# A change to a kernel

A Trainium2 kernel in raw Bass. Each change is traced through the code before it is run; then its result is given, and at the end why.

## The inputs

From the reference program:

~~~python
D_MODEL = 1024
BATCH = 1
SEQ = 512
DEPTH = 1
MEM_LEN = 256
MLA_HEADS = 8
QK_NOPE = 64
QK_ROPE = 32
V_HEAD = 64
Q_LORA = 256
KV_LORA = 256
ROPE_THETA = 10000.0
Q_BLOCK = 128
S5_GROUP_CH = 16
S5_WIDTH = 512
S5_GROUPS = S5_WIDTH // S5_GROUP_CH
S5_STATE = 64
DT_MIN = 1e-3
DT_MAX = 1e-1
XATTN_HEADS = 4
XATTN_HEAD_DIM = 128
N_EXPERTS = 64
TOP_K = 8
N_EXPERT_GROUPS = 8
TOPK_GROUPS = 4
EXPERT_FF = 256
SHARED_FF = 256
ROUTED_SCALE = 2.5
MOE_BLOCK = 128
LN_EPS = 1e-5
RMS_EPS = 1e-6
DEEPNORM_ALPHA = (2.0 * DEPTH) ** 0.25
DEEPNORM_BETA = (8.0 * DEPTH) ** -0.25
IN_SIZES = (Q_LORA, KV_LORA, QK_ROPE, S5_WIDTH, D_MODEL, D_MODEL)
IN_WIDTH = sum(IN_SIZES)
IN_OFFSETS = tuple(int(v) for v in np.cumsum(IN_SIZES)[:-1])
_first_inputs = first_inputs
_narrow_inputs = first_inputs
D_MIX = D_MODEL
D_A = D_MIX // 2
D_B = D_MIX - D_A
HEAD_DIM = 64
H_A = D_A // HEAD_DIM
H_B = D_B // HEAD_DIM
N_KV = 2
GQA = H_B // N_KV
D_KV = N_KV * HEAD_DIM
CHUNK = 128
N_GATES = 3
def setup_inputs(seed=0):
    out = dict(first_inputs(seed))
    for name, value in second_inputs(seed + 1).items():
        if name != "x":
            out[name + "_2"] = value
    return out
def setup_inputs(seed=0):
    import zlib
    import numpy as np
    out = dict(_drawn_inputs(seed))
    spreads = {}
    factors = {}
    for name, (base, spread) in spreads.items():
        noise = np.random.default_rng([zlib.crc32(name.encode()), seed]).standard_normal(out[name].shape)
        drawn = base * np.exp(spread * noise) if base else spread * noise
        out[name] = __import__('jax').numpy.asarray(drawn.astype(out[name].dtype))
    for name, factor in factors.items():
        out[name] = (out[name] * factor).astype(out[name].dtype)
    return out
~~~

## The kernel

This version passes the check below. Parts that the changes do not touch are left out, as marked.

~~~python
from contextlib import ExitStack
import numpy as np
import concourse.bass as bass
from concourse import mybir
F32 = mybir.dt.float32
I32 = mybir.dt.int32
U32 = mybir.dt.uint32
ALU = mybir.AluOpType
ACT = mybir.ActivationFunctionType
AX = mybir.AxisListType.X
P = 128
T = 512
NT = T // P
D = 1024
KD = D // P
# ... lines 16 to 19 left out
NST = NG * NS // P
# ... lines 21 to 30 left out
FT = 22
# ... lines 32 to 40 left out
RING = 12
PW_ = 1024
COLS = {}
def _cols():
    at = 0
    for name, n in (("q_norm_g", 2), ("kv_norm_g", 2), ("mem_g", 8), ("mem_b", 8), ("s5_d", 4),
                    ("norm_mix", 8), ("out_a", 4), ("out_b", 4), ("norm_ffn", 8), ("a_re", 16),
# ... lines 48 to 54 left out
NORM = {"hq": 0, "mem": 4, "ln1": 6, "ln2": 10, "h2": 14, "h4": 18, "final": 22}
def _requests():
# ... lines 57 to 59 left out
            r.append((n % 8, 1))
            n += 1
    r += [(8, 4), (12, 4), (8, 4)]
    for k in (4, 4):
        for _ in range(k):
            r.append((n % 8, 1))
            n += 1
# ... lines 67 to 73 stand in the diff
        self.n, self.read, self.by, self.where, self.before = {}, {}, {}, {}, {}
        count = {"act": 0, "dve": 0}
        last = {}
        at = 0
        turn = {}
        last_s5 = max(k for k, tile in enumerate(order) if tile[0] == "s5y")
        for k, (name, i, by) in enumerate(order):
            key = (name, i)
            assert key not in self.n, key
            self.n[key] = k + 1
            count[by] += 1
            self.read[key] = count[by]
            self.by[key] = by
            if name in OWN_BANKS:
                pool = OWN_BANKS[name]
                bank = pool[turn.get(name, 0) % len(pool)]
                turn[name] = turn.get(name, 0) + 1
            else:
                bank = at % (banks if k > last_s5 else banks - 1)
                at += 1
            self.where[key] = bank
            self.before[key] = last.get(bank)
            last[bank] = key
        self.total = len(order)
        self.order = order
    def last_before(self, name, bank):
        n = self.n[name, 0]
        return [(w, i) for w, i, _ in self.order[:n - 1] if self.where[w, i] == bank][-1]
    def full(self, name, i):
        return self.n[name, i]
    def done(self, name, i):
        return self.read[name, i]
ATT_IN = {2: 9, 5: 10}
ATT_OUT = {0: 6, 1: 7, 2: 8, 5: 9, 8: 10}
def psum_order():
    o = []
    add = lambda name, i, by: o.append((name, i, by))
# ... lines 111 to 220 left out
    for m in range(4):
        add("s2", m, "dve")
    for w in range(NW + 2):
        if 1 <= w <= NW:
            add("pt2", 5 * (w - 1), "dve")
        if w < NW:
            for m in range(4, 6):
                add("s2", 8 * w + m, "dve")
        if 1 <= w <= NW:
            add("pt2", 5 * (w - 1) + 1, "act")
            add("pt2", 5 * (w - 1) + 2, "dve")
        if w < NW:
            for m in range(6, 8):
                add("s2", 8 * w + m, "dve")
        if 1 <= w <= NW:
            add("pt2", 5 * (w - 1) + 3, "act")
        if w + 1 < NW:
            for m in range(2):
                add("s2", 8 * (w + 1) + m, "dve")
        if w >= 2 and w % 2 == 1:
            add("o2", (w - 3) // 2, "act")
        if 1 <= w <= NW:
            add("pt2", 5 * (w - 1) + 4, "act")
        if w + 1 < NW:
# ... lines 245 to 254 stand in the diff
    return o
G_UNITS = 3 * KD // 2
Z_UNITS = 3
F0 = G_UNITS + Z_UNITS
def panel_plan():
    p = [("u", i, ("u", i)) for i in range(4)]
# ... lines 261 to 280 left out
    for what, c0, z in (("zq", 0, 0), ("kc", 0, None), ("zq", 2, 1), ("ksw", 0, 2), ("kc", 1, None)):
# ... lines 282 to 382 left out
    at = 0
# ... lines 384 to 392 left out
        at, n = COLS[name]
# ... lines 394 to 439 left out
def build(nc, a, out, scratch):
    plan = Plan(psum_order(), 8)
    with ExitStack() as ctx:
        def sb(name, n, dt=F32):
            return ctx.enter_context(nc.sbuf_tensor(name, [P, n], dt))
        def sem(name):
            return ctx.enter_context(nc.semaphore(name))
        bank = [ctx.enter_context(nc.psum_tensor(f"bank{i}", [P, 512], F32)) for i in range(8)]
        def tile(name, i):
            return bank[plan.where[name, i]]
# ... lines 450 to 454 left out
        ring = sb("ring", RING * PW_)
# ... lines 456 to 463 left out
        def col(name, i):
            at, _ = COLS[name]
            return cols[:, at + i:at + i + 1]
# ... lines 467 to 469 left out
        def fm(slab, k, at=0):
            return slab[:, at + k * T:at + (k + 1) * T]
        def tm(slab, t):
            return slab[:, t * D:(t + 1) * D]
# ... lines 474 to 513 left out
        memT = slab6
# ... lines 515 to 597 left out
        x4, h4, h4T = slab4, slab3, slab1
# ... lines 599 to 601 left out
        b11, b12 = [blocks(h4T[:, 0:2048])[:, :, 256 * j:256 * j + 256] for j in range(2)]
        b21, b22 = [blocks(h4T[:, 2048:4096])[:, :, 256 * j:256 * j + 256] for j in range(2)]
        tb1, tb2, tb3, tb4 = [blocks(work[:, 1024 * i:1024 * i + 1024]) for i in range(4)]
        def sums(n, i):
            at = 2048 * (n % 2) + 512 * (i - 1)
            return s5x[:, at:at + 512]
        def kept(n, i):
            at = 4096 + 1024 * (n % 2) + 256 * i
            return work[:, at:at + 256]
        def unit_out(n):
            j = n // 2
            if n % 2 == 0:
                return slab8[:, 1024 * (j % 2):1024 * (j % 2) + 1024]
            home, at = (slab2, j) if j < 4 else (slab3, j - 4) if j < 8 else (slab6, j - 8) if j < 10 else (slab7, 0)
            return home[:, 1024 * at:1024 * at + 1024]
# ... lines 617 to 624 stand in the diff
            return [x[:, at[i]:at[i] + kn * T].rearrange("p (k n) -> p k n", k=kn)[:, :, 256 * j:256 * j + 256]
                    for i in range(2) for j in range(2)]
        xb, yb = g_blocks(xT, (0, 2048), 4), g_blocks(yT, (0, 1024), 2)
        xt = [slab4[:, 1024 * i:1024 * i + 1024].rearrange("p (k n) -> p k n", k=4) for i in range(4)]
        yt = [slab7[:, 512 * i:512 * i + 512].rearrange("p (k n) -> p k n", k=2) for i in range(4)]
        zb = g_blocks(h2T, (0, 2048), 4)
        zt = [work[:, 1024 * i + 1024:1024 * i + 2048].rearrange("p (k n) -> p k n", k=4) for i in range(4)]
        z_out = [slab6[:, 0:1024], slab6[:, 1024:2048], slab8[:, 0:1024]]
        def z_panels(z):
            return [panel_at["ksw" if z == 2 else "zq", 2 * (z % 2) + i] for i in range(2)]
        def z_weights(z):
            return [ring[:, slot(n) * PW_ + 512 * j:slot(n) * PW_ + 512 * j + 512] for n in z_panels(z) for j in range(2)]
# ... lines 637 to 686 left out
        act_evac = sem("act_evac")
        dve_evac = sem("dve_evac")
        landed = [sem(f"landed{i}") for i in range(RING)]
# ... lines 690 to 692 left out
        var_ready, rstd_ready = sem("var_ready"), sem("rstd_ready")
        sumsq_ready = sem("sumsq_ready")
        norm_ready = sem("norm_ready")
# ... lines 696 to 726 left out
        unit_part, unit_kept, unit_read = sem("unit_part"), sem("unit_kept"), sem("unit_read")
        sums_ready, t_ready, gate_ready, actf_ready = sem("sums_ready"), sem("t_ready"), sem("gate_ready"), sem("actf_ready")
# ... lines 729 to 732 left out
        def slot(n):
            return (n if n < N1 else n - N1 + 4) % RING
        def uses(n):
            if n < N1:
                return n // RING + 1
            before = len([m for m in range(N1) if m % RING == slot(n)])
            return before + (n - N1) // RING + 1
        panel_at = {(w, i): n for n, (w, i, _) in enumerate(PANELS)}
        def panel(what, i):
            n = panel_at[what, i]
            return ring[:, slot(n) * PW_:(slot(n) + 1) * PW_]
        block = ctx.enter_context(nc.Block())
        @block.sync
        def _(sp):
            def load_panel(n):
                if n >= RING:
                    if n < N1:
                        key = PANELS[n - RING][2]
                        if key[0] == "unit":
                            sp.wait_ge(unit_part, 7 * key[1] + 7)
                        else:
                            sp.wait_ge(psum_full, plan.full(*key))
# ... lines 755 to 761 stand in the diff
                        else:
                            sp.wait_ge(psum_full, plan.full(*key))
                sp.dma_start(ring[:, slot(n) * PW_:(slot(n) + 1) * PW_], a["stream"][n]).then_inc(landed[slot(n)], 16)
            load_panel(0)
            for j in range(2):
                sp.dma_start(xT[:, 2048 * j:2048 * (j + 1)], a["x_fm"][:, 2048 * j:2048 * (j + 1)]).then_inc(in_x[j], 16)
# ... lines 768 to 776 left out
            def panels_done(s0, s1):
                sp.wait_ge(psum_full, max(plan.full(*PANELS[n][2]) for n in range(N1 - RING, N1) if s0 <= slot(n) < s1))
# ... lines 779 to 784 left out
            shared = [slot(n) for n in range(N1 - 4, N1)]
# ... lines 786 to 790 left out
            for t in range(NT):
# ... lines 792 to 795 left out
                sp.dma_start(scratch["x2"][t * P:(t + 1) * P, :], tm(x2, t)).then_inc(x2_stored, 16)
# ... lines 797 to 849 left out
            for t in range(NT):
                sp.wait_ge(norm_ready, NORM["final"] + t + 1)
                sp.dma_start(out[t * P:(t + 1) * P, :], tm(outb, t)).then_inc(out_stored, 16)
# ... lines 853 to 856 left out
        def _(pe):
            closed = [0]
            def free(name, i):
                key = plan.before[name, i]
                if key:
                    pe.wait_ge(act_evac if plan.by[key] == "act" else dve_evac, plan.done(*key))
# ... lines 863 to 866 left out
            def evac(name, i):
                pe.wait_ge(act_evac if plan.by[name, i] == "act" else dve_evac, plan.done(name, i))
            def need(what, i):
                n = panel_at[what, i]
                pe.wait_ge(landed[slot(n)], 16 * uses(n))
# ... lines 872 to 880 left out
            def turn(name, i, blocks, parts=P):
                free(name, i)
                for j, x in enumerate(blocks):
                    mm = nc.tensor.transpose(tile(name, i)[0:parts, j * P:(j + 1) * P], x, ident)
                close(mm, name, i)
# ... lines 886 to 897 left out
                dst = tile("s5y", i // 4)[r, :]
# ... lines 899 to 908 left out
                        tile("s2", 8 * w + m)[:, 0:(q + 1) * P])
# ... lines 910 to 919 left out
                dst = tile("o2", i)
# ... lines 921 to 1028 left out
            def g_product(n, p, w, x, kn):
                i = PART[p]
                if n in (0, G_UNITS):
                    key = plan.last_before("memT" if n == 0 else "kc", i)
# ... lines 1033 to 1315 left out
            for z, c in ((0, None), (None, 0), (1, None), (2, None), (None, 1)):
# ... lines 1317 to 1319 left out
                else:
                    for n in z_panels(z):
                        pe.wait_ge(landed[slot(n)], 16 * uses(n))
                    g_unit(G_UNITS + z, 4, z_weights(z), lambda i: z_sums(z, i), zb, zt, 8)
            pe.wait_ge(unit_kept, F0)
            pe.wait_ge(unit_read, 7 * F0)
# ... lines 1326 to 1413 left out
                        nsa_scores(w + 1, m)
            evac("o2", 3)
            pe.wait_ge(squares_ready, 2)
            free("sb", 0)
            for t in range(NT):
                for c in (0, 3):
# ... lines 1420 to 1425 stand in the diff
                    for k in range(4):
# ... lines 1427 to 1467 stand in the diff
                    free("fd", i)
                mm = nc.tensor.matmul(tile("fd", i)[:, :], x, w, start=(k == 0), stop=(k == KH - 1))
                if k == KH - 1:
                    close(mm, "fd", i)
                return mm
            def plain_steps(k):
                need("fd", 2 * k)
                w = panel("fd", 2 * k)
                for t in range(2):
                    if k == 0 and t == 0:
                        pe.wait_ge(unit_read, 7 * (F0 + UNITS) - 7)
                    elif k == 0:
                        pe.wait_ge(unit_kept, F0 + UNITS)
                    down_step("p1", t, k, a_block(0, 0, k, t), w[:, 0:512])
                if k == 0:
                    pe.wait_ge(unit_read, 7 * (F0 + UNITS) - 5)
                for t in range(2):
                    down_step("p2", t, k, a_block(0, 1, k, t), w[:, 512:1024])
            def sum_steps(k):
                if k == 0:
                    pe.wait_ge(unit_read, 7 * (F0 + UNITS))
                for p, x, w, n in (("p6", s2_at(k), t2_at(k), 4), ("p7", s3_at(k), t3_at(k), 6)):
                    pe.wait_ge(sums_ready, 4 * (F0 + UNITS) + 8 * k + n)
# ... lines 1491 to 1502 left out
            pe.wait_ge(sums_ready, 4 * (F0 + UNITS) + 8 * KH)
# ... lines 1504 to 1516 left out
        def _(act):
            def full(name, i):
                act.wait_ge(psum_full, plan.full(name, i))
            def copy(name, i, dst, src, scale=1.0):
                full(name, i)
                nc.scalar.activation(dst, src, ACT.Copy, scale=scale).then_inc(act_evac, 1)
            def s5_tables(i):
# ... lines 1524 to 1531 left out
                nc.scalar.activation(c, c, ACT.Sin, scale=-SIN_SCALE, bias=half_pi).then_inc(s5_tab, 1)
            astep = [0]
            def exp(name, n, m, dst, width, freed):
# ... lines 1535 to 1537 left out
                nc.scalar.activation(dst, tile(name, n)[:, 0:width], ACT.Exp, bias=nmax[:, m % 4:m % 4 + 1],
                                     accum_out=rsum[:, m % 4:m % 4 + 1]).then_inc(act_evac, 1)
# ... lines 1540 to 1550 left out
            nc.scalar.activation(sth, phi, ACT.Sin, scale=SIN_SCALE).then_inc(s5_c, 1)
            nc.scalar.activation(absf, phi, ACT.Abs).then_inc(act_step, 1)
            act.wait_ge(act_step, 1)
            nc.scalar.activation(cth, absf, ACT.Sin, scale=-SIN_SCALE, bias=half_pi).then_inc(s5_c, 1)
            astep[0] = 1
            act.wait_ge(rope_arg, 2)
            nc.scalar.activation(rope_q[:, :], rope_q[:, :], ACT.Sin, scale=col("sign", 0)).then_inc(rope_tab, 1)
            nc.scalar.activation(rope_k, rope_k, ACT.Sin, scale=col("sign", 1)).then_inc(rope_tab, 1)
# ... lines 1559 to 1561 left out
            for t in range(NT):
                copy("hqkv", t, hq[:, t, :], tile("hqkv", t)[:, :])
                act.wait_ge(act_evac, plan.done("hqkv", t))
# ... lines 1565 to 1646 left out
                        i = nc.scalar.activation(memT[:, k * 256:(k + 1) * 256], tile("memT", c)[:, 256 * j:256 * j + 256],
                                                 ACT.Identity, scale=col("mem_g", k), bias=col("mem_b", k))
# ... lines 1649 to 1769 left out
            def square(t):
# ... lines 1771 to 1774 left out
                nc.scalar.activation(junk[t], tm(x3, t), ACT.Square, accum_out=sumsq[:, t:t + 1]).then_inc(squared, 1)
            def scaled(t):
                act.wait_ge(rstd_ready, H2_ROOT[t])
                at = REQUESTS[H2_ROOT[t] - 1][0]
                nc.scalar.activation(tm(hid2, t), tm(x3, t), ACT.Copy, scale=rstd[:, at:at + 1]).then_inc(norm_ready, 1)
            def tile_turned(t):
                for h in range(2):
# ... lines 1782 to 1786 left out
                    i.then_inc(act_evac, 1)
            def uv_out(i):
                full("uv", i)
                nc.scalar.activation((ug, vg)[i % 2][:, i // 2, :], tile("uv", i)[:, :], ACT.Gelu_apprx_tanh).then_inc(act_evac, 1)
# ... lines 1791 to 1796 left out
            for t in range(NT):
# ... lines 1798 to 1804 left out
                if t == 1:
                    act.wait_ge(norm_ready, NORM["h2"] + 4)
                    act.dma_start(gb[:, 0:512], a["rows"][7:8, 0:512].broadcast_to([P, 512])).then_inc(in_ln, 16)
                    act.dma_start(gb[:, D:2 * D], a["rows"][6:7, :].broadcast_to([P, D])).then_inc(in_ln, 16)
            act.wait_ge(act_evac, plan.done("uv", 7))
# ... lines 1810 to 1812 left out
            for z in range(Z_UNITS):
                n = G_UNITS + z
                act.wait_ge(unit_part, 7 * n + 1)
                if z == 2:
                    act.wait_ge(unit_read, 7 * n - 7)
                nc.scalar.activation(z_kept(z, 0), bank[PART["p1"]][:, 0:256], ACT.Copy).then_inc(unit_kept, 1)
                if z < 2:
                    act.wait_ge(unit_read, 7 * n + 7)
                    nc.scalar.activation(z_out[z], z_out[z], ACT.Copy, scale=64 ** -0.5).then_inc(gate_ready, 1)
            for t in range(NT):
                full("vs", t)
                nc.scalar.activation(vsw[:, t, :], tile("vs", t)[:, 0:256], ACT.Copy)
                nc.scalar.activation(gates[:, t, :], tile("vs", t)[:, 256:280], ACT.Copy).then_inc(act_evac, 1)
            act.wait_ge(cmp_ready, 1)
            nc.scalar.activation(gates, gates, ACT.Sigmoid).then_inc(act_ready, 1)
            for c in range(4):
                full("ck", c)
                dst = (h1k, h1v)[c // 2][:, c % 2, :].rearrange("p (j n) -> p j n", j=2)[:, :, 0:NC_]
                nc.scalar.activation(dst, tile("ck", c)[:, 0:62].rearrange("p (j n) -> p j n", j=2),
                                     ACT.Gelu_apprx_tanh).then_inc(act_evac, 1)
            act.wait_ge(dve_evac, plan.done("sv", 7))
# ... lines 1834 to 1839 left out
            i.then_inc(act_evac, 1)
# ... lines 1841 to 1847 left out
            def nsa_exp(w, m):
                q, j = m // 2, m % 2
                at = 8 * (w % 2) + m
                act.wait_ge(dve_evac, plan.done("s2", 8 * w + m))
# ... lines 1852 to 1854 left out
            def nsa_turned(w, m):
                full("pt2", 5 * w + m)
                if w >= 2:
                    if w % 2 == 0:
                        act.wait_ge(values_done, w // 2)
                    else:
                        full("o2", (w - 2) // 2)
                nc.scalar.activation(nsa_pT(w, 512 * m, 512 * m + 512), tile("pt2", 5 * w + m)[:, :], ACT.Copy).then_inc(act_evac, 1)
            for w in range(NW + 2):
# ... lines 1864 to 1874 left out
                    for m in range(6, 8):
                        nsa_exp(w, m)
                if w >= 2 and w % 2 == 1:
                    i = (w - 3) // 2
                    full("o2", i)
                    nc.scalar.activation(fm(bsq, i), tile("o2", i)[:, :], ACT.Square).then_inc(bsq_ready, 1)
# ... lines 1881 to 1895 stand in the diff
                copy("fd", t, p1_kept[t], tile("fd", t)[:, :])
        @block.vector
        def _(dve):
            step = [0]
            asked = [0]
            def mark(ins):
                step[0] += 1
                ins.then_inc(dve_step, 1)
                return step[0]
            def link(ins):
                dve.wait_ge(dve_step, mark(ins))
            def full(name, i):
                dve.wait_ge(psum_full, plan.full(name, i))
            def ts(out_, in_, s1, s2, op0, op1=ALU.bypass):
                return nc.vector.tensor_scalar(out_, in_, s1, s2, op0, op1)
            def tt(out_, x, y, op):
                return nc.vector.tensor_tensor(out_, x, y, op)
            def stt(out_, x, s, y, op0, op1):
                return nc.vector.scalar_tensor_tensor(out_, x, s, y, op0, op1)
            def copy(name, i, dst, src):
                full(name, i)
                nc.vector.tensor_copy(dst, src).then_inc(dve_evac, 1)
# ... lines 1918 to 1935 left out
            for b, dst in ((0, rope_q[:, :]), (1, rope_k)):
# ... lines 1937 to 1945 left out
                ts(dst, krope, -PI_LIM, None, ALU.max).then_inc(rope_arg, 1)
                dve.wait_ge(rope_arg, b + 1)
            def s5_turns(i):
# ... lines 1949 to 1954 left out
                ts(s5f, s5f, -0.5, 0.5, ALU.max, ALU.min).then_inc(s5_frac, 1)
            def s5_core(i):
# ... lines 1957 to 1969 left out
                dve.wait_ge(dve_evac, plan.done("s5i", i))
# ... lines 1971 to 1975 left out
            def s5_y(j):
                full("s5y", j)
                stt(fm(yT, j), fm(uT, j), col("s5_d", j), tile("s5y", j)[:, :], ALU.mult, ALU.add).then_inc(dve_evac, 1)
                dve.wait_ge(dve_evac, plan.done("s5y", j))
                nc.vector.tensor_copy(tiny[:, 2:3], tiny[:, 0:1]).then_inc(y_ready, 1)
            def root(src, scale, eps):
                at, w = REQUESTS[asked[0]]
                asked[0] += 1
                ts(var[:, at:at + w], src, scale, eps, ALU.mult, ALU.add).then_inc(var_ready, 1)
# ... lines 1985 to 1989 left out
            def layer_norm(x, k, affine, dst=None):
                r, n = pending[k]
                dve.wait_ge(rstd_ready, n)
# ... lines 1993 to 2000 left out
            pending = {}
# ... lines 2002 to 2032 left out
            p0, p1, p2 = [u.rearrange("p (i n) -> p i n", i=NST) for u in (s5wr, s5wi, s5zr[0])]
# ... lines 2034 to 2109 left out
            def add_parts(n, x, kept_at, bank_of):
                p1, u2, u3, u4 = [kept_at(i) for i in range(4)]
                def add(dst, p, y, part=None):
                    dve.wait_ge(unit_part, 7 * n + PART[p] + 1)
                    if part:
                        dve.wait_ge(unit_read, 7 * n + part)
                    tt(dst, bank_of(p), y, ALU.add).then_inc(unit_read, 1)
                dve.wait_ge(unit_kept, n + 1)
                add(x[:, 0:256], "p2", p1)
                add(u2, "p6", p1)
                add(u4, "p5", u2, part=2)
                add(u3, "p7", u2)
                add(x[:, 768:1024], "p5", u3, part=4)
                add(x[:, 256:512], "p3", u4)
                add(x[:, 512:768], "p4", u3)
            def token_block(i, out_, x, y):
                if i > 0:
                    dve.wait_ge(t_ready, i)
                tt(out_, x, y, ALU.subtract).then_inc(t_ready, 1)
            def four_sums(n, at, a11, a12, a21, a22, between=()):
                for s_, (i, x, y, op) in enumerate(((1, a21, a22, ALU.add), (2, at(1), a11, ALU.subtract),
                                                    (3, a11, a21, ALU.subtract), (4, a12, at(2), ALU.subtract))):
                    if between:
                        token_block(*between[s_])
                    if i in (2, 4):
                        dve.wait_ge(sums_ready, 4 * n + i // 2)
                    tt(at(i), x, y, op).then_inc(sums_ready, 1)
            def blocks_of(t0, h, t):
                h11, h12, h21, h22 = h
                return ((t0, t[0], h12, h11), (t0 + 1, t[1], h22, t[0]), (t0 + 2, t[2], h22, h12), (t0 + 3, t[3], h21, t[1]))
# ... lines 2140 to 2285 left out
            n, done = pick(0, score), []
# ... lines 2287 to 2446 left out
                s = tile("kc", c)
# ... lines 2448 to 2459 left out
            dve.wait_ge(act_evac, plan.done("hT2", 7))
# ... lines 2461 to 2468 left out
            dve.wait_ge(unit_read, 7 * F0)
            dve.wait_ge(sumsq_ready, 8 + NT)
            rv, n = root(sumsq[:, 0:4], 1.0 / 512, 1e-6)
            dve.wait_ge(rstd_ready, n)
# ... lines 2473 to 2477 left out
            dve.wait_ge(act_evac, plan.done("vs", 3))
# ... lines 2479 to 2486 left out
            for qt in range(NT):
# ... lines 2488 to 2491 left out
                dve.wait_ge(dve_evac, plan.done("sc", qt))
# ... lines 2493 to 2506 left out
            dve.wait_ge(rstd_ready, n)
            for i in range(8):
# ... lines 2509 to 2511 left out
                stt(tm(x4, t)[:, h_], tile("woa", i)[:, :], ra[:, t:t + 1], tm(x3, t)[:, h_], ALU.mult, ALU.add).then_inc(dve_evac, 1)
# ... lines 2513 to 2523 left out
                nc.vector.tensor_tensor_reduce(nsa_p(w, j, q), tile("s2", 8 * w + m)[:, 0:width], mask4[:, 4 * P - width:4 * P],
                                               -1.0, 3.0e38, ALU.add, ALU.min, nsa_min[:, at:at + 1]).then_inc(dve_evac, 1)
# ... lines 2526 to 2533 left out
            def nsa_scale(w, m):
                at = 8 * (w % 2) + m
                x = nsa_p(w, m % 2, m // 2)
                ts(x, x, nsa_fac[:, at:at + 1], None, ALU.mult).then_inc(scaled_dve, 1)
            def nsa_turned(w, m):
                full("pt2", 5 * w + m)
                if w >= 2:
                    if w % 2 == 0:
                        dve.wait_ge(values_done, w // 2)
                    else:
                        full("o2", (w - 2) // 2)
                nc.vector.tensor_copy(nsa_pT(w, 512 * m, 512 * m + 512), tile("pt2", 5 * w + m)[:, :]).then_inc(dve_evac, 1)
# ... lines 2546 to 2560 left out
                    nsa_turned(w - 1, 2)
                if w < NW:
                    for m in range(6, 8):
                        nsa_mask(w, m)
                    link(nsa_factor(w, 0))
                    for m in range(4):
                        nsa_scale(w, m)
# ... lines 2568 to 2573 stand in the diff
                for half in range(2):
                    i = 2 * t + half
                    full("wob", i)
                    x = tm(x4, t)[:, half * 512:half * 512 + 512]
# ... lines 2578 to 2616 stand in the diff
            dve.wait_ge(actf_ready, KH)
            def down_sums(k):
                for h in range(2):
                    at = panel_at["fd", 2 * k + h]
                    dve.wait_ge(landed[slot(at)], 16 * uses(at))
                if k >= 2:
                    dve.wait_ge(ffn_used, k - 1)
                left, right = panel("fd", 2 * k), panel("fd", 2 * k + 1)
                w11, w21, w12, w22 = left[:, 0:512], left[:, 512:1024], right[:, 0:512], right[:, 512:1024]
                a11, a12, a21, a22 = [actf[2 * k + j][:, 256 * i:256 * i + 256] for i in range(2) for j in range(2)]
                done = 4 * (F0 + UNITS) + 8 * k
                tt(s1_at(k), a21, a22, ALU.add).then_inc(sums_ready, 1)
                tt(t1_at(k), w12, w11, ALU.subtract).then_inc(sums_ready, 1)
                dve.wait_ge(sums_ready, done + 1)
                tt(s2_at(k), s1_at(k), a11, ALU.subtract).then_inc(sums_ready, 1)
                dve.wait_ge(sums_ready, done + 2)
                tt(t2_at(k), w22, t1_at(k), ALU.subtract).then_inc(sums_ready, 1)
                tt(s3_at(k), a11, a21, ALU.subtract).then_inc(sums_ready, 1)
                tt(t3_at(k), w22, w12, ALU.subtract).then_inc(sums_ready, 1)
                dve.wait_ge(sums_ready, done + 3)
                tt(s4_at(k), a12, s2_at(k), ALU.subtract).then_inc(sums_ready, 1)
                dve.wait_ge(sums_ready, done + 4)
                tt(t4_at(k), w21, t2_at(k), ALU.subtract).then_inc(sums_ready, 1)
            for k in range(KH):
                down_sums(k)
            def x_block(i, j, t):
                return tm(x4, 2 * i + t)[:, 512 * j:512 * j + 512]
            def part(p, t):
                i = 2 * DOWN_PARTS.index(p) + t
                full("fd", i)
                return tile("fd", i)[:, :]
            def read(p, t):
                dve.wait_ge(dve_evac, plan.done("fd", 2 * DOWN_PARTS.index(p) + t))
            for t in range(2):
# ... lines 2651 to 2653 left out
                dve.wait_ge(act_evac, plan.done("fd", t))
                read("p2", t)
                tt(x, x, p1_kept[t], ALU.add).then_inc(unit_read, 1)
            for t in range(2):
                tt(u2_kept[t], part("p6", t), p1_kept[t], ALU.add).then_inc(dve_evac, 1)
                read("p6", t)
                x = x_block(0, 1, t)
                tt(x, x, u2_kept[t], ALU.add).then_inc(unit_read, 1)
            for t in range(2):
                tt(u3_kept[t], part("p7", t), u2_kept[t], ALU.add).then_inc(dve_evac, 1)
                read("p7", t)
                for j in range(2):
                    x = x_block(1, j, t)
                    tt(x, x, u3_kept[t], ALU.add).then_inc(unit_read, 1)
            dve.wait_ge(unit_read, 7 * (F0 + UNITS) + 8)
# ... lines 2669 to 2674 left out
            def finish_tile(t):
                r, n = pending[4 + t]
                dve.wait_ge(rstd_ready, n)
                stt(tm(outb, t), tm(x4, t), r, gb[:, D:2 * D], ALU.mult, ALU.mult).then_inc(norm_ready, 1)
# ... lines 2679 to 2690 left out
        def _(pool):
            answered = [0]
            def answer(k=1):
                for _ in range(k):
# ... lines 2695 to 2697 left out
                    nc.gpsimd.tensor_tensor(rstd[:, at:at + w], var[:, at:at + w], minus_half[:, 0:w], ALU.pow).then_inc(rstd_ready, 1)
            psteps = [0]
            def link(ins):
                psteps[0] += 1
                ins.then_inc(pool_step, 1)
# ... lines 2703 to 2709 left out
            def s5_rotate(i):
# ... lines 2711 to 2713 left out
                if i >= 2:
                    j = i - 2
                    if j % 4 == 3:
                        pool.wait_ge(psum_full, plan.full("s5y", j // 4))
# ... lines 2718 to 2889 left out
~~~

## The check

Each version is built for the chip and then run in the instruction-level simulator with its race detector on. The run must end, and the outputs must be finite and agree with the reference within bounds. A version can fail by a data race, a semaphore race, a deadlock, NaN or inf, wrong values, a read of memory that it has not written, or a refusal by the build. The simulator fills memory that was never written with NaN and refuses most reads of bytes that still belong to an earlier tile. The race detector takes semaphore waits and drains, with what follows from them, as order. Queue order serves between TensorE's matmuls and transposes, except in the row-tile case below; on another engine it does not order a compute instruction's write after an earlier compute instruction's read, whatever the distance. It also counts as data races, when nothing orders them, two engines on one PSUM bank and 32-partition quadrant, reads included; two matmuls from different row tiles of one tiling mode into one bank and quadrant; and two Pool instructions in which different Q7 cores both read or both write the same 16 partitions, the cores being counted from each operand's start partition. A wait on an engine's compute instruction covers its earlier compute instructions. Most reads of SBUF or PSUM bytes last written under another tensor's name are refused, padding included.

## Change 1, to the kernel above

~~~diff
--- before.py
+++ after.py
@@ -67,7 +67,8 @@
     return r
 REQUESTS = _requests()
 H2_ROOT = [14, 16, 18, 19]
-OWN_BANKS = {"kc": (7,), "memT": (7,), "s5y": (7,), "s2": (0, 1, 2, 3), "pt2": (4, 5), "o2": (6, 7), "fd": (2, 3, 4, 6, 5, 7, 0, 1)}
+OWN_BANKS = {"kc": (7,), "memT": (7,), "s5y": (7,), "s2": (0, 1, 2, 3), "pt2": (4, 5), "o2": (6, 7), "fd": (6, 7, 0, 2, 1, 3, 4, 5),
+             "wob": (0, 1, 2, 3, 4, 5, 6, 7), "h4T": (0, 1, 2, 3)}
 DOWN_PARTS = ("p1", "p2", "p6", "p7", "p5", "p3", "p4")
 class Plan:
     def __init__(self, order, banks):
@@ -245,10 +246,14 @@
             for m in range(2, 4):
                 add("s2", 8 * (w + 1) + m, "dve")
     add("sb", 0, "dve")
-    for i in range(8):
+    for i in range(6):
         add("wob", i, "dve")
-    for c in range(KD):
-        add("h4T", c, "act" if c % 2 else "dve")
+    for i in range(4):
+        add("h4T", i, "act")
+    for i in range(6, 8):
+        add("wob", i, "dve")
+    for i in range(4, 8):
+        add("h4T", i, "act" if i % 2 else "dve")
     for p in DOWN_PARTS:
         for t in range(2):
             add("fd", 2 * DOWN_PARTS.index(p) + t, "act" if p == "p1" else "dve")
@@ -617,8 +622,15 @@
         UNITS = FT
         PART = {p: i for i, p in enumerate(("p1", "p2", "p5", "p6", "p7", "p3", "p4"))}
         READ = {p: i for i, p in enumerate(("p2", "p6", "p5 first", "p7", "p5", "p3", "p4"))}
+        FIRST = [(0, "p1"), (0, "p2"), (1, "p1"), (1, "p2")] + [(n, p) for p in ("p3", "p5", "p6", "p7", "p4") for n in range(2)]
+        FIRST_READ = [(0, "p2"), (1, "p2")] + [(n, p) for n in range(2) for p in ("p6", "p5 first", "p7", "p5", "p3")] + [(0, "p4"), (1, "p4")]
+        def unit_at(n, p):
+            return FIRST.index((n, p)) if n < 2 else 7 * n + PART[p]
+        def read_at(n, p):
+            return FIRST_READ.index((n, p)) if n < 2 else 7 * n + READ[p]
+        UNIT_AT = {unit_at(n, p): (n, p) for n in range(FT) for p in PART}
         def unit_bank(n, p):
-            return bank[(7 * n + PART[p]) % 8][:, 0:256]
+            return bank[(4 + unit_at(n, p)) % 8][:, 0:256]
         outb = slab1
         KH = FT // 2
         def g_blocks(x, at, kn):
@@ -755,7 +767,7 @@
                     elif n - N1 >= RING:
                         key = PANELS[n - RING][2]
                         if key[0] == "unit":
-                            sp.wait_ge(unit_part, 7 * key[1] + 7)
+                            sp.wait_ge(unit_part, 7 * max(key[1], F0 + 1) + 7 if key[1] >= F0 else 7 * key[1] + 7)
                         elif key[0] == "ffn":
                             sp.wait_ge(ffn_used, key[1] + 1)
                             sp.wait_ge(sums_ready, 4 * (F0 + UNITS) + 8 * key[1] + 8)
@@ -1420,6 +1432,10 @@
                     mm = nc.tensor.matmul(tile("sb", 0)[:, t:t + 1], bsq[:, c * T + t * P:c * T + (t + 1) * P],
                                           ones_f[:, 0:1], start=(c == 0), stop=(c == 3))
             close(mm, "sb", 0)
+            def turn_half(a):
+                pe.wait_ge(norm_ready, NORM["h4"] + 2 * a + 2)
+                for i in range(4):
+                    turn("h4T", 4 * a + i, [tm(h4, t)[:, c * P:(c + 1) * P] for c in (2 * i, 2 * i + 1) for t in (2 * a, 2 * a + 1)])
             for i in range(8):
                 t, half = i // 2, i % 2
                 if i == 0:
@@ -1427,41 +1443,72 @@
                         need("wob", k)
                 product("wob", i, [fm(bT, k)[:, t * P:(t + 1) * P] for k in range(4)],
                         [panel("wob", k)[:, half * 512:half * 512 + 512] for k in range(4)])
-            for c in range(KD):
-                pe.wait_ge(norm_ready, NORM["h4"] + 4)
-                turn("h4T", c, [tm(h4, t)[:, c * P:(c + 1) * P] for t in range(NT)])
-            evac("h4T", 6)
-            evac("h4T", 7)
+                if i == 5:
+                    turn_half(0)
             def unit_product(n, p, w, x):
-                i = PART[p]
-                old, was = (n - 2, "p4") if i == 0 else (n - 1, [q for q in PART if PART[q] == i - 1][0])
-                if old >= 0 and was == "p1":
-                    pe.wait_ge(unit_kept, F0 + old + 1)
-                elif old >= 0:
-                    pe.wait_ge(unit_read, 7 * (F0 + old) + READ[was] + 1)
+                at = unit_at(n, p)
+                if at >= 8:
+                    old, was = UNIT_AT[at - 8]
+                    if was == "p1":
+                        pe.wait_ge(unit_kept, F0 + old + 1)
+                    else:
+                        pe.wait_ge(unit_read, 7 * F0 + read_at(old, was) + 1)
                 for k in range(4):
                     mm = nc.tensor.matmul(unit_bank(n, p), w[:, k * P:(k + 1) * P], x[:, k, :], start=(k == 0), stop=(k == 3))
                 mm.then_inc(unit_part, 1)
-            for n in range(UNITS):
+            def unit_panels(n):
+                return panel(("fg", "fu")[n % 2], 2 * (n // 2)), panel(("fg", "fu")[n % 2], 2 * (n // 2) + 1)
+            def unit_step(n, p):
+                wa, wb = unit_panels(n)
+                made = 4 * (F0 + n)
+                if p == "p1":
+                    unit_product(n, p, wa[:, 0:512], b11)
+                elif p == "p2":
+                    unit_product(n, p, wa[:, 512:1024], b21)
+                elif p == "p5":
+                    pe.wait_ge(sums_ready, made + 1)
+                    pe.wait_ge(t_ready, 13)
+                    unit_product(n, p, sums(n, 1), tb1)
+                elif p == "p6":
+                    pe.wait_ge(sums_ready, made + 2)
+                    pe.wait_ge(t_ready, 14)
+                    unit_product(n, p, sums(n, 2), tb2)
+                elif p == "p7":
+                    pe.wait_ge(sums_ready, made + 3)
+                    pe.wait_ge(t_ready, 15)
+                    unit_product(n, p, sums(n, 3), tb3)
+                elif p == "p3":
+                    pe.wait_ge(sums_ready, made + 4)
+                    unit_product(n, p, sums(n, 4), b22)
+                else:
+                    pe.wait_ge(t_ready, 16)
+                    unit_product(n, p, wb[:, 512:1024], tb4)
+            for n in range(2):
+                name = ("fg", "fu")[n]
+                need(name, 0)
+                need(name, 1)
+                if n == 0:
+                    evac("wob", 5)
+                    evac("h4T", 1)
+                else:
+                    evac("wob", 6)
+                unit_step(n, "p1")
+                if n == 0:
+                    evac("h4T", 3)
+                else:
+                    evac("wob", 7)
+                unit_step(n, "p2")
+            turn_half(1)
+            evac("h4T", 6)
+            evac("h4T", 7)
+            for n, p in FIRST[4:]:
+                unit_step(n, p)
+            for n in range(2, UNITS):
                 name, j = ("fg", "fu")[n % 2], n // 2
                 need(name, 2 * j)
                 need(name, 2 * j + 1)
-                wa, wb = panel(name, 2 * j), panel(name, 2 * j + 1)
-                unit_product(n, "p1", wa[:, 0:512], b11)
-                unit_product(n, "p2", wa[:, 512:1024], b21)
-                pe.wait_ge(sums_ready, 4 * (F0 + n) + 1)
-                pe.wait_ge(t_ready, 12 + 1)
-                unit_product(n, "p5", sums(n, 1), tb1)
-                pe.wait_ge(sums_ready, 4 * (F0 + n) + 2)
-                pe.wait_ge(t_ready, 12 + 2)
-                unit_product(n, "p6", sums(n, 2), tb2)
-                pe.wait_ge(sums_ready, 4 * (F0 + n) + 3)
-                pe.wait_ge(t_ready, 12 + 3)
-                unit_product(n, "p7", sums(n, 3), tb3)
-                pe.wait_ge(sums_ready, 4 * (F0 + n) + 4)
-                unit_product(n, "p3", sums(n, 4), b22)
-                pe.wait_ge(t_ready, 16)
-                unit_product(n, "p4", wb[:, 512:1024], tb4)
+                for p in ("p1", "p2", "p5", "p6", "p7", "p3", "p4"):
+                    unit_step(n, p)
             def down_step(p, t, k, x, w):
                 i = 2 * DOWN_PARTS.index(p) + t
                 if k == 0:
@@ -1881,15 +1928,27 @@
                     nc.scalar.activation(fm(bT, i), tile("o2", i)[:, :], ACT.Copy, scale=col("out_b", i)).then_inc(act_evac, 1)
                 if 1 <= w <= NW:
                     nsa_turned(w - 1, 4)
-            for c in range(1, KD, 2):
-                copy("h4T", c, fm(h4T, c), tile("h4T", c)[:, :], col("norm_ffn", c))
-            for n in range(UNITS):
-                act.wait_ge(unit_part, 7 * (F0 + n) + 1)
+            def half_turned(i):
+                full("h4T", i)
+                for j in range(2):
+                    c = 2 * (i % 4) + j
+                    ins = nc.scalar.activation(fm(h4T, c)[:, 256 * (i // 4):256 * (i // 4) + 256], tile("h4T", i)[:, 256 * j:256 * j + 256],
+                                               ACT.Copy, scale=col("norm_ffn", c))
+                ins.then_inc(act_evac, 1)
+            for i in range(4):
+                half_turned(i)
+            for n in range(2):
+                act.wait_ge(unit_part, 7 * F0 + unit_at(n, "p1") + 1)
+                nc.scalar.activation(kept(n, 0), unit_bank(n, "p1"), ACT.Copy).then_inc(unit_kept, 1)
+            for i in (5, 7):
+                half_turned(i)
+            for n in range(1, UNITS):
                 if n >= 2:
-                    act.wait_ge(unit_read, 7 * (F0 + n) - 7)
-                nc.scalar.activation(kept(n, 0), unit_bank(n, "p1"), ACT.Copy).then_inc(unit_kept, 1)
+                    act.wait_ge(unit_part, 7 * (F0 + n) + 1)
+                    act.wait_ge(unit_read, max(7 * (F0 + n) - 7, 7 * F0 + 14))
+                    nc.scalar.activation(kept(n, 0), unit_bank(n, "p1"), ACT.Copy).then_inc(unit_kept, 1)
                 if n % 2 == 1:
-                    act.wait_ge(unit_read, 7 * (F0 + n))
+                    act.wait_ge(unit_read, 7 * (F0 + n) if n > 1 else 7 * F0 + 13)
                     x = unit_out(n - 1)
                     nc.scalar.activation(x, x, ACT.Silu).then_inc(gate_ready, 1)
             for t in range(2):
@@ -2568,6 +2627,19 @@
             full("sb", 0)
             nc.vector.tensor_copy(sumsq[:, 0:4], tile("sb", 0)[:, 0:4]).then_inc(dve_evac, 1)
             dve.wait_ge(dve_evac, plan.done("sb", 0))
+            def weight_sums(n, between=()):
+                name, j = ("fg", "fu")[n % 2], n // 2
+                for m in (2 * j, 2 * j + 1):
+                    at = panel_at[name, m]
+                    dve.wait_ge(landed[slot(at)], 16 * uses(at))
+                if n >= 2:
+                    dve.wait_ge(unit_part, 7 * (F0 + n - 2) + 7 if n > 3 else 7 * F0 + 14)
+                wa, wb = panel(name, 2 * j), panel(name, 2 * j + 1)
+                four_sums(F0 + n, lambda i: sums(n, i), wa[:, 0:512], wa[:, 512:1024], wb[:, 0:512], wb[:, 512:1024], between)
+            def h4_scale(t):
+                r, n = pending[t]
+                dve.wait_ge(rstd_ready, n)
+                ts(tm(h4, t), tm(x4, t), r, None, ALU.mult).then_inc(norm_ready, 1)
             rb, n = root(sumsq[:, 0:4], 1.0 / 512, 1e-6)
             dve.wait_ge(rstd_ready, n)
             for t in range(NT):
@@ -2578,39 +2650,54 @@
                     stt(x, tile("wob", i)[:, :], rb[:, t:t + 1], x, ALU.mult, ALU.add).then_inc(dve_evac, 1)
                 dve.wait_ge(dve_evac, plan.done("wob", 2 * t + 1))
                 ask_rms(tm(x4, t), t)
-            for t in range(NT):
-                r, n = pending[t]
-                dve.wait_ge(rstd_ready, n)
-                ts(tm(h4, t), tm(x4, t), r, None, ALU.mult).then_inc(norm_ready, 1)
-            for c in range(0, KD, 2):
-                full("h4T", c)
-                ts(fm(h4T, c), tile("h4T", c)[:, :], col("norm_ffn", c), None, ALU.mult).then_inc(dve_evac, 1)
-            def weight_sums(n, between=()):
-                name, j = ("fg", "fu")[n % 2], n // 2
-                for m in (2 * j, 2 * j + 1):
-                    at = panel_at[name, m]
-                    dve.wait_ge(landed[slot(at)], 16 * uses(at))
-                if n >= 2:
-                    dve.wait_ge(unit_part, 7 * (F0 + n - 2) + 7)
-                wa, wb = panel(name, 2 * j), panel(name, 2 * j + 1)
-                four_sums(F0 + n, lambda i: sums(n, i), wa[:, 0:512], wa[:, 512:1024], wb[:, 0:512], wb[:, 512:1024], between)
-            for c in range(KD):
-                if c % 2 == 1:
-                    dve.wait_ge(act_evac, plan.done("h4T", c))
-            dve.wait_ge(dve_evac, plan.done("h4T", KD - 2))
-            weight_sums(0, blocks_of(12, (b11, b12, b21, b22), (tb1, tb2, tb3, tb4)))
-            weight_sums(1)
+                if t >= 1:
+                    h4_scale(t - 1)
+                if t in (0, 2):
+                    weight_sums(t // 2)
+            h4_scale(3)
+            for i in (4, 6):
+                full("h4T", i)
+                for j in range(2):
+                    c = 2 * (i % 4) + j
+                    ins = ts(fm(h4T, c)[:, 256:512], tile("h4T", i)[:, 256 * j:256 * j + 256], col("norm_ffn", c), None, ALU.mult)
+                ins.then_inc(dve_evac, 1)
+            dve.wait_ge(act_evac, plan.done("h4T", 7))
+            dve.wait_ge(dve_evac, plan.done("h4T", 6))
+            for b in blocks_of(12, (b11, b12, b21, b22), (tb1, tb2, tb3, tb4)):
+                token_block(*b)
+            def first_units():
+                def add(n, dst, p, y, part=None):
+                    dve.wait_ge(unit_part, 7 * F0 + unit_at(n, p) + 1)
+                    if part:
+                        dve.wait_ge(unit_read, 7 * F0 + read_at(n, part) + 1)
+                    tt(dst, unit_bank(n, p), y, ALU.add).then_inc(unit_read, 1)
+                dve.wait_ge(unit_kept, F0 + 2)
+                for n in range(2):
+                    add(n, unit_out(n)[:, 0:256], "p2", kept(n, 0))
+                for n in range(2):
+                    x = unit_out(n)
+                    p1, u2, u3, u4 = [kept(n, i) for i in range(4)]
+                    add(n, u2, "p6", p1)
+                    add(n, u4, "p5", u2, part="p6")
+                    add(n, u3, "p7", u2)
+                    add(n, x[:, 768:1024], "p5", u3, part="p7")
+                    add(n, x[:, 256:512], "p3", u4)
+                for n in range(2):
+                    add(n, unit_out(n)[:, 512:768], "p4", kept(n, 2))
+            first_units()
+            weight_sums(2)
             for n in range(UNITS):
                 j = n // 2
                 x = unit_out(n)
                 if n % 2 == 0 and j >= 2:
                     dve.wait_ge(actf_ready, j - 1)
-                add_parts(F0 + n, x, lambda i: kept(n, i), lambda p: unit_bank(n, p))
+                if n >= 2:
+                    add_parts(F0 + n, x, lambda i: kept(n, i), lambda p: unit_bank(n, p))
                 if n % 2 == 1:
                     dve.wait_ge(unit_read, 7 * (F0 + n) + 7)
                     dve.wait_ge(gate_ready, KD + 2 + j + 1)
                     tt(x, x, unit_out(n - 1), ALU.mult).then_inc(actf_ready, 1)
-                if n + 2 < UNITS:
+                if 0 < n < UNITS - 2:
                     weight_sums(n + 2)
             dve.wait_ge(unit_part, 7 * (F0 + UNITS))
             dve.wait_ge(unit_read, 7 * (F0 + UNITS))
~~~

### Trace

1. Hunks in order.
 - `OWN_BANKS`: new `fd` order; `wob` gets banks 0-7, `h4T` banks 0-3.
 - `psum_order`: sb, wob 0-5, h4T 0-3 (act), wob 6-7, h4T 4-7 (odd act, even dve), fd.
 - `FIRST`, `FIRST_READ`, `unit_at`, `read_at`, `UNIT_AT`; `unit_bank` shifts by 4.
 - sync: the panel-reuse wait on `unit_part` for the first FFN units.
 - PE: `turn_half`, interleaved units 0 and 1, new bank waits.
 - ACT: `half_turned`, early `kept` copies, changed Silu wait.
 - DVE: `weight_sums` and `h4_scale` inside the wob loop, `first_units`, late token blocks.

2. Do the plan's counts match each engine's program?
 - PE closes sb, wob 0-5, `turn_half(0)` (h4T 0-3), wob 6-7, `turn_half(1)` (h4T 4-7): equal to the plan.
 - ACT evacuates h4T 0,1,2,3, then 5,7, then fd 0,1. The `kept` copies between raise `unit_kept`, not `act_evac`. Equal.
 - DVE evacuates wob 0-7, then h4T 4 and 6. Equal.
 - sb keeps its bank, because the running `at` only loses tiles that follow it.

3. Is the half-wise transpose laid out correctly? Tile 4a+i takes blocks (2i,2a), (2i,2a+1), (2i+1,2a), (2i+1,2a+1). ACT reads columns 256j for c = 2(i%4)+j and writes tokens 256(i//4) onward of `fm(h4T, c)`. Tiles 0,1 therefore fill b11 (chunks 0-3, tokens 0-255), tiles 2,3 fill b21, tiles 4,5 fill b12 and 6,7 fill b22. Every element of `h4T` is written once.

4. Does PE read b11 and b21 after they are written? `evac("h4T", 1)` precedes (0,p1), which uses b11. `evac("h4T", 3)` precedes (0,p2), which uses b21. Unit 1 follows on the same queue after the same waits. b22 is used by (0,p3), after `evac("h4T", 6)` and `evac("h4T", 7)`; the first covers DVE's tiles 4 and 6, the second ACT's 5 and 7. Closed.

5. Banks of the first 14 products, (4+at)%8: (0,p1) 4, (0,p2) 5, (1,p1) 6, (1,p2) 7, p3 of both 0,1, p5 2,3, p6 4,5, p7 6,7, p4 0,1. The Trainium skill's PSUM page makes a matmul beside another engine's read in one bank and quadrant an error, so each predecessor must be drained.
 - Banks 4,5 held wob4, wob5: `evac("wob", 5)` covers both.
 - Bank 6: `evac("wob", 6)`; bank 7: `evac("wob", 7)`.
 - Banks 0-3 held h4T 4-7: step 4's waits.
 - at 8, (0,p6): old (0,p1), `unit_kept` F0+1. At 9: old (0,p2), `unit_read` 7F0+1. At 10: old (1,p1), kept F0+2. At 11: (1,p2), read +2.
 - at 12: old (0,p3), FIRST_READ index 6, wait +7. At 13: (1,p3), index 11, wait +12.
 - at 14 (unit 2 p1): old (0,p5), index 5, its second read, wait +6. At 20: old (0,p4), wait +13. At 21: old (1,p4), wait +14.
 - at 22: old (2,p1), kept F0+3. Middle and later units follow the regular branch, with READ["p5"]=4 as the second read.

6. Transposes in `turn_half`: `free` makes h4T 0-3 wait for DVE's wob 0-3, and h4T 4-7 for ACT's h4T 0-3. Closed by `plan.before`.

7. Where do the last units meet `fd`? Unit 20 p4: (4+146)%8 = 6. Unit 21: p1 7, p2 0, p5 1, p6 2, p7 3, p3 4, p4 5. fd 0 is bank 6, after `unit_read` 7(F0+UNITS)-7. fd 1 is bank 7, after `unit_kept` F0+UNITS. fd 2,3 are banks 0,2, after -5, meaning two reads of unit 21, p2 and p6. fd 4-7 are banks 1,3,4,5, after all reads. The new `fd` tuple fits exactly.

8. Arithmetic of `first_units`. Read order: p2 of both; then per unit p6, p5, p7, p5, p3; then p4 of both. This is FIRST_READ. u4 waits for p6's read, so u2 is written; u3 on the same engine follows that wait. The second p5 read waits for p7, which covers u3 and the earlier u4, so p3+u4 and p4+u3 are safe. Kept slots 0 and 1 have `unit_kept` F0+2. The formulae equal those of `add_parts`.

9. Can it deadlock?
 - `turn_half(0)` needs norm 20, i.e. `h4_scale(1)`, run in DVE's t=2 after wob 4,5, which PE has already issued.
 - DVE's t=0 `weight_sums(0)` needs only panels landed. The first four FFN panels reuse slots of panels 12 earlier. If the four wob panels directly precede them, those are older than wob; the panel list's tail is left out.
 - ACT's second `kept` needs (1,p1), hence wob6, which DVE reads at t=3 without ACT. `turn_half(1)` needs norm 22, `h4_scale(3)`, again without later work.
 - (0,p4) needs read +7, whose operands p6, p5, p7, p3 of unit 0 are issued before it; (1,p4) likewise. No cycle.
 - ACT's n=1 Silu waits +13, the count of (0,p4). DVE n=1 waits +14, then `gate_ready`. ACT n=2 waits +14. Consistent.

10. Buffer reuse. `weight_sums(2)` and (3) wait for `unit_part` 7F0+14, after every read of the first sums. The loop runs 0 < n < 20, giving sums 3-21, with 2 issued beforehand. `kept(2,0)` waits `unit_read` +14. For panel keys F0 and F0+1 sync waits 7F0+14; each p3 waited for all four sums, so DVE's weight reads are covered too.

11. Token blocks: 12-15 run after `dve.wait_ge(act_evac, plan.done("h4T", 7))` and the wait for h4T 6, so b11-b22 are complete; `t_ready` reaches 13-16, which PE awaits.

12. Do earlier writes hit live data? h4 (slab3), `s5x`, slab1 and `kept` are now written earlier. Waiting for sb's evacuation covers previous DVE work, and `full("sb", 0)` all previous PE work. Still live are bT until wob7 and whatever scratch `ask_rms` writes. `kept` follows all wob matmuls on PE, but the h4, `s5x` and first-half h4T writes do not. The definitions of bT and `ask_rms` are left out, so no collision can be shown. x4 is slab4, apart from these.

13. Operand legality: the new ACT and DVE copies read 256 fp32 columns of a bank into SBUF, with a per-partition column scale; PE writes only PSUM. Nothing illegal appears.

14. Weighing: bank rotation, counters, data halves and waits all close. The riskiest new access is (1,p1) and (1,p2) entering banks 6 and 7 while DVE finishes wob; `evac("wob", 6)` and `evac("wob", 7)` close it. The remaining doubt is the hidden aliasing of step 12, which would appear as a data race. The forecast is a pass.

Verdict before the run: it passes the check (chance of passing: 77 in 100).

### Result

The version passed the check. It also gave the right result on a Trainium2 chip.

## Why change 1 passed

A near version failed with a data race:

~~~text
RaceCondition: Single-core race (core 0)
READ(ring) without proper synchronization with prior op WRITE(ring) that updates landed5 to 176, but this READ only waited on landed5 >= 160. The prior op is SDMA packets on HWDGE queue of SP (qSPDynamicHW) engines 0,1,2,3,4,5,6,7,8,9,10,11,12,13,14,15 (#256 on engine 0).
Prior Instruction I-518 :  SP DMACopy wait:S[unit_part]>=112 out=[dt.float32@ring_set+5120:[[12288, 128], [1, 1024]]] in=[dt.float32@stream_set+15466496:[[1024, 128], [1, 1024]]] queue=qSPDynamicHW mode=Copy oob_is_err=True cce_op=AluOpType.bypass single_packet=False ant_dge_precooked=True  update:S[landed5]+=16
[cut]
~~~

From that version to this one:

~~~diff
--- before.py
+++ after.py
@@ -768,5 +768,5 @@
                         key = PANELS[n - RING][2]
                         if key[0] == "unit":
-                            sp.wait_ge(unit_part, 7 * key[1] + 7)
+                            sp.wait_ge(unit_part, 7 * max(key[1], F0 + 1) + 7 if key[1] >= F0 else 7 * key[1] + 7)
                         elif key[0] == "ffn":
                             sp.wait_ge(ffn_used, key[1] + 1)
@@ -2684,5 +2684,5 @@
                     add(n, x[:, 256:512], "p3", u4)
                 for n in range(2):
-                    add(n, unit_out(n)[:, 512:768], "p4", kept(n, 3))
+                    add(n, unit_out(n)[:, 512:768], "p4", kept(n, 2))
             first_units()
             weight_sums(2)
~~~

The place most easily broken is the reuse of the ring slots of units 0 and 1. With `FIRST`, their products interleave, so a unit's seventh product is no longer the seventh increment of `unit_part`. With F0 = 12 + 3 = 15, the old wait for unit 0's panel is 7·15+7 = 112. At 112 the last product done is `(0, "p5")`, at index 6. `(0, "p4")`, which multiplies `wb[:, 512:1024]`, stands at index 12 and completes at 118.

The near version's message shows this wait, `wait:S[unit_part]>=112`, on the DMA that overwrites ring offset 5120, slot 5. A reader that had waited only for `landed5 >= 160` was still open; it is likely the `(0, "p4")` matmul, since each `p3` already waited for all four sums on DVE.

`7 * max(key[1], F0 + 1) + 7` gives 119 for both units, the count after `(1, "p4")`. The rule, that a slot may be refilled only after its last reader has finished, comes from the code and the message.

The other differing line, `kept(n, 3)` against `kept(n, 2)`, would add u4 where `add_parts` adds u3. The message says nothing about it; its effect on values was not run.

The trace in hindsight. The forecast was right. Step 10 decided it: "For panel keys F0 and F0+1 sync waits 7F0+14", which is 119, after every product of both units, while the wait for `p3` covers DVE's reads of the panels. Step 8 closed the second differing line, with p4 added to u3. Step 14 ranked banks 6 and 7 as the riskiest access; that closes too, but the slot reuse of step 10 is where the near version failed. Step 9's panel order and step 12's aliasing of bT and the scratch of `ask_rms` rested on left-out lines; the pass settles both for the simulator, and the chip run gave the right result.

To carry over. When two units' products are interleaved, recount every wait on their shared counter, above all the DMA wait that refills a weight slot: it must reach the last product that reads the slot, not the unit's former total.
